# A change to a kernel

A Trainium2 kernel in Tile for eight cores. Each change is traced through the code before it is run; then its result is given, and at the end why.

## The inputs

From the reference program:

~~~python
D_MODEL = 2048
BATCH = 1
SEQ = 128
DEPTH = 1
DEC_BATCH = 1
DEC_SEQ = 512
PAST_LEN = 256
GRID_W = 64
N_HEADS_A = 8
HEAD_K = 128
HEAD_V = 128
WIDTH_A = N_HEADS_A * HEAD_V
N_GROUPS_B = 8
GROUP_C = 128
WIDTH_B = N_GROUPS_B * GROUP_C
MIX_WIDTH = WIDTH_A + WIDTH_B
SGU_CHUNK = 128
DELTA_CHUNK = 64
SHORT_CONV = 5
FFN_CONV = 3
D_FF = 5632
N_MOD = 6
EPS = 1e-6
QK_WIDTH = N_HEADS_A * HEAD_K
QKV_WIDTH = 2 * QK_WIDTH + WIDTH_A
IN_OFFSETS = (QKV_WIDTH, QKV_WIDTH + WIDTH_A, QKV_WIDTH + WIDTH_A + 2 * N_HEADS_A,
              QKV_WIDTH + WIDTH_A + 4 * N_HEADS_A, QKV_WIDTH + WIDTH_A + 4 * N_HEADS_A + WIDTH_B)
P_IN = QKV_WIDTH + WIDTH_A + 4 * N_HEADS_A + 2 * WIDTH_B
kernel_name = "hybrid_gdn_gmlp_flow_step"
_first_inputs = setup_float32
_narrow_inputs = setup_float32
~~~

The reference program's inputs, by name, type and shape, before any split over the cores:

~~~text
x_prompt: bfloat16 [1, 128, 2048]
x_sample: bfloat16 [1, 512, 2048]
state_fwd: bfloat16 [1, 1, 8, 128, 128]
state_bwd: bfloat16 [1, 1, 8, 128, 128]
c: bfloat16 [1, 2048]
c_ctx: bfloat16 [2048]
w_ada: bfloat16 [1, 2048, 12288]
b_ada: bfloat16 [1, 12288]
norm1_w: bfloat16 [1, 2048]
w_in: bfloat16 [1, 2048, 6176]
conv_a_w: bfloat16 [1, 1, 5, 3072]
a_log: bfloat16 [1, 2, 8]
dt_bias: bfloat16 [1, 2, 8]
gdn_norm_w: bfloat16 [1, 128]
sgu_norm_w: bfloat16 [1, 1024]
sgu_w: bfloat16 [1, 8, 128, 128]
sgu_b: bfloat16 [1, 8, 128]
w_out: bfloat16 [1, 2048, 2048]
norm2_w: bfloat16 [1, 2048]
w_up: bfloat16 [1, 2048, 11264]
ffn_conv_w: bfloat16 [1, 3, 3, 11264]
ffn_conv_b: bfloat16 [1, 11264]
w_down: bfloat16 [1, 5632, 2048]
final_norm_w: bfloat16 [2048]
~~~

## The kernel

This version passes the check below. Parts that the changes do not touch are left out, as marked.

~~~python
from collections import deque
import ml_dtypes
import numpy as np
import concourse.bass as bass
from concourse import mybir
F32 = mybir.dt.float32
BF = mybir.dt.bfloat16
A = mybir.AluOpType
AF = mybir.ActivationFunctionType
AX = mybir.AxisListType.X
SP = {mybir.EngineType.SP}
ALLC = ("core_a", "core_b", "hbm")
GROUPS = [list(range(8))]
D = 2048
KT = 16
EPS = 1e-6
FF = 704
LEVELS = (1, 2, 4, 8, 16, 32, 64)
def input_shard_spec():
    return {
        "c": (None, ALLC),
        "c_ctx": (ALLC,),
# ... lines 23 to 37 left out
    ident = (p == f).astype(np.float32)
# ... lines 39 to 60 left out
def kernel(tc, ins, outs):
    nc = tc.nc
    te, ve, se, po, sy = nc.tensor, nc.vector, nc.scalar, nc.gpsimd, nc.sync
    def exchange(out, src, stream=None, **pat):
        with tc.collective(replica_groups=GROUPS, shared_outs=[out], sems=1, stream=stream) as cc:
            (recv,) = cc.sems
            inc = cc.remote_dma_broadcast_einops(out, src, remote_sem=recv, **pat)
            cc.wait_inc(recv, inc, acquire=[out])
    def gather(out, src, pattern="R p f -> S p R f", stream=None):
        exchange(out, src, stream, repeat=pattern)
    def alltoall(out, src, pattern="R p S f -> S p R f", stream=None):
        exchange(out, src, stream, rearrange=pattern)
    pid = nc.partition_id()
# ... lines 74 to 79 left out
    bg = bg_cm.__enter__()
    ps_cm = tc.psum_pool(name="ps", bufs=4)
    psp = ps_cm.__enter__()
    def at(kb, shape, dt, name, bufs=1):
        return bg.tile(shape, dt, name=name, offset=int(kb * 1024), bufs=bufs)
    def bank(tag="f", dt=F32):
        return psp.tile([128, 512 if dt == F32 else 1024], dt, name="ps_" + tag, tag=tag)
    ca = per.tile([128, 256], BF, name="ca")
    sy.dma_start(out=ca[:], in_=ca_d[:, :])
    ident, ones = ca[:, 0:128], ca[:, 128:256]
    stA, stB, stC, stD = (per.tile([128, 128], BF, name="st" + n) for n in "ABCD")
    for st_ in (stB, stA, stD, stC):
        ve.memset(st_[:], 0.0)
    def rows(ap):
        return ap.rearrange("(a p) -> a p", p=128)
    se.dma_start(out=stB[0:2, :], in_=rows(ins["c_ctx"][:]))
    se.dma_start(out=stB[2:4, :], in_=rows(ins["c"][0, :]))
    se.dma_start(out=stA[0:96, :], in_=rows(ins["b_ada"][0, :]))
    se.dma_start(out=stA[96:112, :], in_=rows(ins["norm1_w"][0, :]))
    se.dma_start(out=stA[112:114, :], in_=rows(ins["norm2_w"][0, :]))
    se.dma_start(out=stA[114:116, :], in_=rows(ins["final_norm_w"][:]))
# ... lines 101 to 105 left out
    wab = per.tile([128, KT, 32], BF, name="wab")
    NCB = 256 + 512 + 7 * 128
    cb = per.tile([128, NCB], BF, name="cb")
# ... lines 109 to 111 left out
    adb = per.tile([128, 2, 2], BF, name="adb")
# ... lines 113 to 115 left out
    st0 = per.tile([128, 2, 128], BF, name="st0")
    sguw = per.tile([128, 128], BF, name="sguw")
    sgub = per.tile([1, 128], BF, name="sgub")
    snw = per.tile([128, 128], BF, name="snw")
    xo = per.tile([128, 5, 256], BF, name="xo")
    ada2 = [at(56 + 8 * q, [128, 2, 2048], BF, f"ada2_{q}") for q in range(4)]
    wo = at(100, [128, KT, 256], BF, "wo")
    def load_x(i):
        sy.dma_start(out=xt[i][:], in_=ins["x_prompt"][0] if i == 0 else ins["x_sample"][0, (i - 1) * 128 : i * 128, :])
    def load_w(dst, col):
        sy.dma_start(out=dst, in_=w_in[:, :, bass.ds(col + pid * 128, 128)])
    mhalf = per.tile([128, 1], F32, name="mhalf")
    po.memset(mhalf[:], -0.5)
    epst = per.tile([128, 1], F32, name="epst")
    po.memset(epst[:], EPS)
    def rsqrt(out, src):
        return po.tensor_tensor(out, src, mhalf[0 : out.shape[0], :].to_broadcast([out.shape[0], out.shape[-1]]), op=A.pow)
    def rsqrt_act(out, src, scale):
        return se.activation(out, src, AF.Abs_reciprocal_sqrt, scale=scale, bias=epst[0 : out.shape[0], :])
    with tc.manual_schedule(engines=SP):
# ... lines 136 to 142 left out
    csil = per.tile([128, 2, 2], BF, name="csil")
# ... lines 144 to 146 left out
    colA = per.tile([128, 128], F32, name="colA")
    mods = per.tile([128, 96, 2], F32, name="mods")
    def ada_mm(wtile, lo, n, pm):
        for t in range(n):
            for k in range(2):
                te.matmul(
                    pm[:, (lo + t) * 2 : (lo + t) * 2 + 2],
                    lhsT=wtile[:, k, t * 128 : (t + 1) * 128],
                    rhs=csil[:, k, :],
                    start=k == 0,
                    stop=k == 1,
                )
    def mod_sum(lo, n, rec):
        o = mods[:, lo : lo + n].rearrange("p t v -> p (t v)")
        ve.tensor_reduce(o, rec.rearrange("p r f -> p f r"), axis=AX, op=A.add)
        ve.tensor_tensor(
            mods[:, lo : lo + n],
            mods[:, lo : lo + n],
            colA[:, lo : lo + n].unsqueeze(2).to_broadcast([128, n, 2]),
            op=A.add,
        )
    ssx = per.tile([128, 6], F32, name="ssx")
    rsx = per.tile([128, 6], F32, name="rsx")
    hT = at(0, [128, KT, 640], BF, "hT")
    hflat = hT[:].rearrange("p k t -> p (k t)")
    def ss_act(i, a, b, c):
        se.activation(hflat[:, i * D + a : i * D + b], xt[i][:, a:b], AF.Square, accum_out=ssx[:, c : c + 1])
    def ss_dve(i, a, b, c):
        ve.scalar_tensor_tensor(
            hflat[:, i * D + a : i * D + b], xt[i][:, a:b], 1.0, xt[i][:, a:b], A.mult, A.mult, accum_out=ssx[:, c : c + 1]
        )
    def rstd_x(i):
        ve.tensor_scalar(rsx[:, i : i + 1], ssx[:, i : i + 1], 1.0 / D, EPS, A.mult, A.add)
        rsqrt(rsx[:, i : i + 1], rsx[:, i : i + 1])
    def scale_x(i):
        ve.tensor_scalar(xt[i][:], xt[i][:], rsx[:, i : i + 1], None, A.mult)
    first = per.tile([1, 1], BF, name="first")
    first_f = per.tile([1, 1], F32, name="first_f")
    a1 = per.tile([128, 16, 2], F32, name="a1")
# ... lines 186 to 188 left out
    with tc.manual_schedule(engines={mybir.EngineType.DVE, mybir.EngineType.Activation}):
# ... lines 190 to 214 left out
    with tc.manual_schedule(engines=SP):
        load_w(wq[:, 1], 1024)
        sy.dma_start(out=wab[:], in_=w_in[:, :, 4096:4128])
        sy.dma_start(out=cb[:], in_=cb_d[:, :])
        sy.dma_start(out=adb[:, 0, :], in_=ins["a_log"][0].rearrange("d h -> (d h)").partition_broadcast(128))
        sy.dma_start(out=adb[:, 1, :], in_=ins["dt_bias"][0].rearrange("d h -> (d h)").partition_broadcast(128))
# ... lines 221 to 224 left out
        sy.dma_start(out=stD[15:16, :], in_=ins["gdn_norm_w"][:, :])
# ... lines 226 to 230 left out
        sy.dma_start(out=snw[:], in_=ins["sgu_norm_w"][0].partition_broadcast(128))
        sy.dma_start(out=sguw[:], in_=ins["sgu_w"][0, 0])
        sy.dma_start(out=sgub[:], in_=ins["sgu_b"][0])
        load_w(wt[:, 1], 3072)
        load_w(wu[:], 4128)
        sy.dma_start(out=st0[:, 0, :], in_=ins["state_fwd"][0, 0, 0])
        sy.dma_start(out=st0[:, 1, :], in_=ins["state_bwd"][0, 0, 0])
# ... lines 238 to 240 left out
        sy.dma_start(out=xo[:, 0, :], in_=ins["x_prompt"][0, :, bass.ds(pid * 256, 256)])
# ... lines 242 to 252 left out
        sy.dma_start(out=stC[90:99, h * 64 : h * 64 + 64], in_=fcw[:, bass.ds(base + 640 + pid * FF, 64)])
# ... lines 254 to 272 left out
    CH = (0, 1, 4, 2, 3)
    GR = ((0, 1), (1, 3), (3, 5))
# ... lines 275 to 278 left out
    ZT = []
# ... lines 280 to 290 left out
    XX = at(47.5, [128, 5, 2, 256], BF, "XX")
# ... lines 292 to 294 left out
    def small(name, dt=F32, shape=(128, 5, 2)):
        return per.tile(list(shape), dt, name=name)
    zm = per.tile([128, 7, 2, 128], BF, name="zm")
    wabs = per.tile([128, KT, 4], BF, name="wabs")
    abt = per.tile([128, 5, 4], F32, name="abt")
# ... lines 300 to 305 left out
    E = per.tile([128, 5, 4, 128], BF, name="E")
    colB = per.tile([128, 16], F32, name="colB")
    gnw = per.tile([128, 1], F32, name="gnw")
# ... lines 309 to 317 left out
    ja = per.tile([128, 128], BF, name="ja")
    jk = per.tile([128, 128], BF, name="jk")
    colC = per.tile([128, 110], F32, name="colC")
    i32 = per.tile([128, 32], BF, name="i32")
    m2 = per.tile([128, 128], F32, name="m2")
    mo = per.tile([128, 4, 2, 2], F32, name="mo")
    a2 = per.tile([128, 2, 2], F32, name="a2")
    sg = per.tile([128, 5, 128], BF, name="sg")
    gsv = at(149, [128, 5, 128], BF, "gsv")
    uT = at(150.25, [128, 640], BF, "uT")
    sst = per.tile([128, 5], F32, name="sst")
    rsv = per.tile([128, 5], F32, name="rsv")
    ssr = per.tile([128, 8, 5], F32, name="ssr")
    swT = per.tile([128, 128], BF, name="swT")
    obT = per.tile([128, 640], BF, name="obT")
    svn = at(152.75, [128, 5, 128], BF, "svn")
    idf = per.tile([128, 128], F32, name="idf")
    sso = per.tile([128, 5], F32, name="sso")
    rso = per.tile([128, 5], F32, name="rso")
    oaS = [per.tile([128, n], BF, name=f"oaS{q}") for q, n in enumerate((128, 256, 256))]
    og = per.tile([128, 5, 128], BF, name="og")
    Sb = per.tile([128, 2, 4, 128], BF, name="Sb")
    sto = per.tile([128, 2, 128], BF, name="sto")
    xoT = at(42.25, [128, 2, 640], BF, "xoT")
    nth = [0]
    def scratch():
        nth[0] += 1
        return at(44 + nth[0] % 3, [128, 256], F32, f"th{nth[0]}")
    def silu2(dst, src, n):
        for a in range(0, n, 256):
            b = min(n, a + 256)
            th = scratch()
            se.activation(th[:, 0 : b - a], src[:, a:b], AF.Tanh, scale=0.5)
            ve.scalar_tensor_tensor(dst[:, a:b], th[:, 0 : b - a], 1.0, src[:, a:b], A.add, A.mult)
    fills = deque()
    def fill(n):
        while n > 0 and fills:
            fills.popleft()()
            n -= 1
    def fill_project(w, evac_s, evac_p):
        box = {}
        def sample(k):
            if k == 0:
                box["s"] = bank("f")
            for kk in (k, k + 1):
                te.matmul(
                    box["s"][:], lhsT=w[:, kk, :], rhs=hT[:, kk, 128:640], start=kk == 0, stop=kk == KT - 1
                )
            if k == KT - 2:
                evac_s(box["s"][:])
        def prompt(k):
            if k == 0:
                box["p"] = bank("f")
            for kk in range(k, k + 8):
                te.matmul(
                    box["p"][:, 0:128], lhsT=w[:, kk, :], rhs=hT[:, kk, 0:128], start=kk == 0, stop=kk == KT - 1
                )
            if k == KT - 8:
                evac_p(box["p"][:, 0:128])
# ... lines 377 to 379 left out
    def fill_tokmajor(w, evac):
# ... lines 381 to 394 left out
        return [[lambda i=i, k=k: piece(i, k) for i in c for k in (0, 8)] for c in ((0,), (1, 2, 3, 4))]
    def conv_in(j):
        p_, s_ = fill_project(
            wq[:, j],
            lambda p: se.copy(xpad[:, j, 134:646], p),
            lambda p: ve.tensor_copy(xpad[:, j, 2:130], p),
        )
        fills.extend(p_ + s_)
    def conv5(dst, i, j):
        off = 0 if i == 0 else 132 + (i - 1) * 128
        for s in range(5):
            te.matmul(
                dst, lhsT=xpad[:, j, off + s : off + s + 128], rhs=dconv[:, j * 5 + s, :], start=s == 0, stop=s == 4
            )
    def cols(ap, m, par):
        return ap.rearrange("p (b t m) -> p b t m", t=2, m=m)[:, :, par, :]
    def cols2(ap, m, par):
        return ap.rearrange("p d (b t m) -> p d b t m", t=2, m=m)[:, :, :, par, :]
    def compact(ap, m):
        return ap.rearrange("p d (b m) -> p d b m", m=m)
    def ATt(i, d):
        return E[:, i, 2 * d, :]
    def XT(i, d):
        return XX[:, CH.index(i), d, (1 - d) * 128 : (1 - d) * 128 + 128]
    ET = mybir.EngineType
# ... lines 420 to 481 left out
    def conv_kq(c):
        i = CH[c]
        pc = bank("g")
        conv5(pc[:, 0:128], i, 0)
        conv5(pc[:, 128:256], i, 1)
        silu2(kq[:, i, :], pc, 256)
# ... lines 488 to 509 left out
    def norm_a(g):
        lo, hi = GR[g]
        for c in range(lo, hi):
            i = CH[c]
            se.activation(ja[:], kq[:, i, 0:128], AF.Square, accum_out=ssq[:, c, 0:1])
            ve.scalar_tensor_tensor(
                jk[:], kq[:, i, 128:256], 1.0, kq[:, i, 128:256], A.mult, A.mult, accum_out=ssq[:, c, 1:2]
            )
        rg = rqk[:, lo:hi].rearrange("p c a -> p (c a)")
        ve.tensor_scalar(rg, ssq[:, lo:hi].rearrange("p c a -> p (c a)"), 4.0 * EPS, None, A.add)
        return rsqrt(rg, rg)
    def norm_b(g):
        for c in range(*GR[g]):
            i = CH[c]
            ve.tensor_scalar(kn[:, i, :], kq[:, i, 128:256], rqk[:, c, 1:2], None, A.mult)
            ve.tensor_scalar(qn[:, i, :], kq[:, i, 0:128], rqk[:, c, 0:1], 128.0**-0.5, A.mult, A.mult)
            pT = bank("g", BF)
            te.transpose(pT[:, 0:128], qn[:, i, :], ident)
            te.transpose(pT[:, 128:256], kn[:, i, :], ident)
            se.copy(kqT[:, i, :], pT[:, 0:256])
    def norm_c(g):
        for c in range(*GR[g]):
            i = CH[c]
            pG = bank("g")
            te.matmul(pG[:, 0:256], lhsT=kqT[:, i, 128:256], rhs=kqT[:, i, :], start=True, stop=True)
            Ei = E[:, i].rearrange("p (d f) t -> p d (f t)", f=2)
            ve.tensor_tensor(Ei, pG[:, 0:256].unsqueeze(1).to_broadcast([128, 2, 256]), Ei, op=A.mult)
    conv_in(2)
    def conv_v(cs):
        p = bank("f")
        for n, i in enumerate(cs):
            conv5(p[:, n * 128 : (n + 1) * 128], i, 2)
        silu2(vv[:, cs[0] : cs[-1] + 1].rearrange("p c e -> p (c e)"), p, 128 * len(cs))
    fills.extend([lambda: conv_v((0,)), lambda: conv_v((1, 2)), lambda: conv_v((3, 4))])
    box2 = {}
    def ada_piece(q, h):
        if q == 0 and h == 0:
            box2["pm"] = bank("f")
        for t in range(8 * h, 8 * h + 8):
            for k in range(2):
                o = (q * 16 + t) * 2
                te.matmul(
                    box2["pm"][:, o : o + 2],
                    lhsT=ada2[q][:, k, t * 128 : (t + 1) * 128],
                    rhs=csil[:, k, :],
                    start=k == 0,
                    stop=k == 1,
                )
        if q == 3 and h == 1:
            ve.tensor_copy(m2[:], box2["pm"][:, 0:128])
    fills.extend([lambda q=q, h=h: ada_piece(q, h) for q in range(4) for h in range(2)])
    kdec = at(136, [128, 5, 2, 128], BF, "kdec")
# ... lines 562 to 564 left out
    def kbgs(g):
        for c in range(*GR[g]):
            for d in range(2):
                i = CH[c]
                po.tensor_scalar(kbg[:, i, d, :], kn[:, i, :], beg[:, i, d : d + 1], 0.0, A.mult, A.add)
    wup = {}
    def operands(c):
        i = CH[c]
        for d in range(2):
            po.tensor_scalar(vb[:, i, d, :], vv[:, i, :], beta[:, i, d : d + 1], 0.0, A.mult, A.add)
            po.tensor_scalar(kdec[:, i, d, :], kn[:, i, :], kdx[:, i, d : d + 1], 0.0, A.mult, A.add)
            if i:
                po.tensor_scalar(qdec[:, i, d, :], qn[:, i, :], egc[:, i, d : d + 1], 0.0, A.mult, A.add)
    def modulation():
        box2["mr2"] = at(20, [128, 8, 128], F32, "mr2")
        gather(box2["mr2"][:], m2[:])
        wup_src = ins["w_up"][0].rearrange("(t p) n -> p t n", p=128)
        for j in (3, 0, 1, 2):
            w_ = wup[j] = at(56 + 11 * j, [128, 4, 1408], BF, f"wup{j}")
            for o, c, n in ((0, 0, FF), (768, 5632, 640), (FF, 6272, 64)):
                sy.dma_start(
                    out=w_[:, :, o : o + n], in_=wup_src[:, 4 * j : 4 * j + 4, bass.ds(c + pid * FF, n)]
                )
    def ffn_conv_cols():
        pC_ = bank("g", BF)
        te.transpose(pC_[:, 0:128], stC[:], ident)
        ve.tensor_copy(colC[:], pC_[:, 0:110])
        for q in range(4):
            ve.tensor_copy(i32[32 * q : 32 * q + 32, :], ident[32 * q : 32 * q + 32, 32 * q : 32 * q + 32])
    fills.append(modulation)
    def evac_g(sl, p):
        n = (sl.stop - sl.start) * 128
        silu2(sg[:, sl].rearrange("p c e -> p (c e)"), p, n)
    def evac_sv(sl, p):
        se.activation(gsv[:, sl].rearrange("p c e -> p (c e)"), p, AF.Gelu_apprx_tanh)
        for i in range(sl.start, sl.stop):
            se.activation(ja[:], gsv[:, i, :], AF.Square, accum_out=sst[:, i : i + 1])
    def after_sv():
        gather(ssr[:], sst[:], stream="s")
    for part_ in fill_tokmajor(wt[:, 0], evac_sv):
        fills.extend(part_)
    fills.append(after_sv)
    g_p, g_s = fill_tokmajor(wt[:, 1], evac_g)
    u_p, u_s = fill_project(
        wu,
        lambda p: se.activation(uT[:, 128:640], p, AF.Gelu_apprx_tanh),
        lambda p: se.activation(uT[:, 0:128], p, AF.Gelu_apprx_tanh),
    )
# ... lines 613 to 639 left out
    def merge_b(li, m, g, p1):
# ... lines 641 to 660 left out
        XS = XX[:, lo:hi].rearrange("p c d (s f) -> p (c d) s f", s=2)
# ... lines 662 to 669 left out
    def sgu_a():
        ve.tensor_reduce(rsv[:], ssr[:].rearrange("p r f -> p f r"), axis=AX, op=A.add)
        ve.tensor_scalar(rsv[:], rsv[:], 1.0 / 1024, EPS, A.mult, A.add)
        rsqrt(rsv[:], rsv[:])
        pw_ = bank("f", BF)
        te.transpose(pw_[:, 0:128], sguw[:], ident)
        ve.tensor_copy(swT[:], pw_[:, 0:128])
    def sgu_b(ch):
        pmx = bank("f")
        n = len(ch) * 128
        c0 = ch[0] * 128
        for q, i in enumerate(ch):
            ve.scalar_tensor_tensor(svn[:, i, :], gsv[:, i, :], rsv[:, i : i + 1], snw[:], A.mult, A.mult)
            o = pmx[:, q * 128 : q * 128 + 128]
            te.matmul(o, lhsT=svn[:, i, :], rhs=swT[:], start=True, stop=False)
            te.matmul(o, lhsT=ones[0:1, :], rhs=sgub[:], start=False, stop=True)
        ve.tensor_tensor(obT[:, c0 : c0 + n], pmx[:, 0:n], uT[:, c0 : c0 + n], op=A.mult)
# ... lines 687 to 689 left out
    SETS = ((0, 128, 0), (128, 256, 1), (384, 256, 1))
    def out_mm(chunks, lo):
        po_ = bank("g")
        for c, i in enumerate(chunks):
            o = po_[:, c * 128 : (c + 1) * 128]
            n = 0
            for d in range(2):
                s = i - 1 if d == 0 else 4 - i
                if i > 0:
                    sb = st0[:, d, :] if s == 0 else Sb[:, d, s, :]
                    te.matmul(o, lhsT=qdT[:, i, d, :], rhs=sb, start=n == 0, stop=False)
                    n += 1
                te.matmul(o, lhsT=ATt(i, d), rhs=vn[:, i, d, :], start=n == 0, stop=d == 1)
                n += 1
            se.activation(ja[:], o, AF.Square, accum_out=sso[:, lo + c : lo + c + 1])
        return po_
    def out_gate(po_, chunks, lo):
        for c, i in enumerate(chunks):
            ve.scalar_tensor_tensor(
                og[:, lo + c, :], po_[:, c * 128 : (c + 1) * 128], rso[:, lo + c : lo + c + 1], sg[:, i, :], A.mult, A.mult
            )
    def out_a(chunks, lo):
        po_ = out_mm(chunks, lo)
        hi = lo + len(chunks)
        rsqrt_act(rso[:, lo:hi], sso[:, lo:hi], 1.0 / 128)
        out_gate(po_, chunks, lo)
    def out_b(chunks, lo, dst):
        pto = bank("g", BF)
        for c, i in enumerate(chunks):
            te.transpose(pto[:, c * 128 : (c + 1) * 128], og[:, lo + c, :], ident)
        ve.tensor_scalar(dst, pto[:, 0 : len(chunks) * 128], gnw[:], None, A.mult)
# ... lines 721 to 723 left out
    xm = [per.tile([128, 2, n], BF, name=f"xm{q}") for q, n in enumerate((130, 256, 256))]
    rsB, h2, sqs, wbanks, ssgs = {}, {}, {}, {}, {}
    def ob_part(si):
        N = SETS[si][1]
        for t in range(2):
            pb = wbanks[si, t] = bank("f")
            for r in range(8):
                te.matmul(
                    pb[:, 0:N], lhsT=wo[:, 8 + r, t * 128 : (t + 1) * 128], rhs=obg[si][:, r], start=r == 0, stop=False
                )
    def oa_part(si):
        c0, N, v = SETS[si]
        for t in range(2):
            pb = wbanks[si, t]
            for r in range(8):
                te.matmul(
                    pb[:, 0:N], lhsT=wo[:, r, t * 128 : (t + 1) * 128], rhs=oaG[si][:, r, :], start=False, stop=r == 7
                )
            xc = x1[:, t, c0 : c0 + N]
            ve.scalar_tensor_tensor(xc, pb[:, 0:N], mo[:, 0, t, v : v + 1], xoT[:, t, c0 : c0 + N], A.mult, A.add)
            if t == 0:
                se.mul(xm[si][:, t, 0:N], xc, a2[:, t, v : v + 1])
            else:
                ve.tensor_scalar(xm[si][:, t, 0:N], xc, a2[:, t, v : v + 1], None, A.mult)
        M = N + 2 if si == 0 else N
        h2[si] = at((154, 116.25, 108)[si], [128, 8, 2, M], BF, f"h2_{si}")
        gather(
            h2[si][:].rearrange("p r t f -> p r (t f)"),
            xm[si][:].rearrange("p t f -> p (t f)"),
            stream=("b", "a", "b")[si],
        )
        sqs[si] = at((148.5, 146.5, 147.5)[si], [128, 2, N], BF, f"sq{si}")
        se.activation(sqs[si][:], x1[:, :, c0 : c0 + N], AF.Square)
    def rstd_gather(si):
        nt = SETS[si][1] // 128
        pss = bank("g")
        for c in range(nt):
            for t in range(2):
                te.matmul(
                    pss[:, c : c + 1],
                    lhsT=sqs[si][:, t, c * 128 : (c + 1) * 128],
                    rhs=ones[:, 0:1],
                    start=t == 0,
                    stop=t == 1,
                )
        ssl = per.tile([128, nt], F32, name=f"ssl{si}")
        se.copy(ssl[:], pss[:, 0:nt])
        ssgs[si] = per.tile([128, 8, nt], F32, name=f"ssg{si}")
        gather(ssgs[si][:], ssl[:], stream=("s", "s", None)[si])
    def rstd_bcast(si):
        nt = SETS[si][1] // 128
        rsl = per.tile([128, nt], F32, name=f"rsl{si}")
        ve.tensor_reduce(rsl[:], ssgs[si][:].rearrange("p r f -> p f r"), axis=AX, op=A.add)
        rsqrt_act(rsl[:], rsl[:], 1.0 / D)
        pbc = bank("g")
        for c in range(nt):
            te.matmul(
                pbc[:, c * 128 : (c + 1) * 128],
                lhsT=rsl[:, c : c + 1].to_broadcast([128, 128]),
                rhs=idf[:],
                start=True,
                stop=True,
            )
        rsB[si] = at((34.5, 52.5, 53.5)[si], [128, nt * 128], F32, f"rsB{si}")
        ve.tensor_copy(rsB[si][:], pbc[:, 0 : nt * 128])
    biasC = per.tile([128, 11, 2], F32, name="biasC")
    padsP = at(158.25, [128, 11, 130], BF, "padsP")
    pd = {}
    def pgrid(ct):
        return pd["s"][:, ct, :].rearrange("p (r f) -> p r f", r=10)
    ORDER = (4, 9, 10, 0, 1, 2, 3, 5, 6, 7, 8)
    cnt = [0]
    def wcols(k, ct):
        o = ct * 128 if ct < 5 else 640 if ct == 10 else 768 + (ct - 5) * 128
        return wup[k // 4][:, k % 4, o : o + 128]
    def up(si, ct):
        N = SETS[si][1]
        M = N + 2 if si == 0 else N
        ps_ = bank("f" if ct % 2 else "g")
        for k in range(KT):
            te.matmul(
                ps_[:, 0:M], lhsT=wcols(k, ct), rhs=h2[si][:, k // 2, k % 2, :], start=k == 0, stop=k == KT - 1
            )
        cnt[0] += 1
        if si == 0:
            ve.tensor_copy(biasC[:, ct, :], ps_[:, 128:130])
            ts = at(169.25 + 0.5 * (cnt[0] % 4), [128, 128], F32, f"ts{cnt[0]}")
        else:
            ts = at(100 + cnt[0] % 4, [128, 256], F32, f"ts{cnt[0]}")
        ve.tensor_tensor(ts[:], ps_[:, 0:N], rsB[si][:], op=A.mult)
        if si == 0:
            se.activation(padsP[:, ct, 1:129], ts[:], AF.Identity, bias=biasC[:, ct, 0:1])
        else:
            se.activation(
                pgrid(ct)[:, 4 * si - 3 : 4 * si + 1, 1:65],
                ts[:].rearrange("p (r f) -> p r f", r=4),
                AF.Identity,
                bias=biasC[:, ct, 1:2],
            )
    dgp = at(24, [128, 11, 9, 32], BF, "dgp")
    pfills = deque()
    def pfill(n):
        while n > 0 and pfills:
            pfills.popleft()()
            n -= 1
    def diag(ct):
        if ct < 10:
            w_ = colC[:, 0:90].rearrange("p (h t c) -> p h t c", h=2, c=5)[:, ct // 5, :, ct % 5]
        else:
            w_ = colC[:, 90:99]
        po.tensor_tensor(
            dgp[:, ct],
            i32[:].unsqueeze(1).to_broadcast([128, 9, 32]),
            w_.unsqueeze(2).to_broadcast([128, 9, 32]),
            op=A.mult,
        )
    pfills.extend([lambda ct=ct: diag(ct) for ct in range(11)])
    def bcol(blocks, name):
        b = per.tile([128, 4], F32, name=name)
        def row(i):
            for cg, ct in blocks[i]:
                po.tensor_copy(
                    b[32 * cg : 32 * cg + 32, i : i + 1], colC[32 * i : 32 * i + 32, 99 + ct : 100 + ct]
                )
        pfills.extend([lambda i=i: row(i) for i in range(4)])
        return b
    TAIL = (
# ... lines 851 to 855 left out
    GATE = tuple(tuple((j, j) for j in range(4)) for _ in range(4))
    VAL = tuple(tuple((j, 5 + j) for j in range(4)) for _ in range(4))
# ... lines 858 to 860 left out
    held = deque()
    def slot(g, li, n=0):
        p1 = merge_a(li, LEVELS[li], g)
        flush()
        held.append((li, LEVELS[li], g, p1))
        fill(n)
    def flush():
        while held:
            merge_b(*held.popleft())
# ... lines 870 to 891 left out
    decays(3)
    fill(1)
    flush()
    kbgs(2)
    decays(4)
    norm_c(2)
    slot(0, 2, 2)
    for n, (g, li) in enumerate(
        ((1, 0), (2, 0), (0, 3), (1, 1), (2, 1), (0, 4), (1, 2), (2, 2), (0, 5), (1, 3), (2, 3), (0, 6), (1, 4))
    ):
        slot(g, li, 2 if n < 3 else 3)
        if 3 <= n <= 7:
            operands(n - 3)
        if n == 10:
            mod_sum(32, 64, box2["mr2"][:])
            ve.tensor_copy(mo[:], mods[:, 32:96].rearrange("p (m t) v -> p m t v", m=4)[:, :, bass.ds(pid * 2, 2), :])
            ve.scalar_tensor_tensor(
                a2[:], mo[:, 2], 1.0, colA[:, 112:114].unsqueeze(2).to_broadcast([128, 2, 2]), A.add, A.mult
            )
            ve.tensor_copy(xm[0][:, :, 128:130], mo[:, 1])
    for d in range(2):
        pv = bank("g")
# ... lines 914 to 916 left out
        else:
            se.copy(vn[:, 0, d, :], pv[:, 0:128])
    fill(max(0, len(fills) - n_late))
    slot(2, 4)
    pP = out_mm((0,), 0)
    ve.tensor_scalar(rso[:, 0:1], sso[:, 0:1], 1.0 / 128, EPS, A.mult, A.add)
    rsqrt(rso[:, 0:1], rso[:, 0:1])
    sgu_a()
    slot(1, 5, 2)
    out_gate(pP, (0,), 0)
    out_b((0,), 0, oaS[0][:])
    oaG[0] = at(162, [128, 8, 128], BF, "oaG0")
    gather(oaG[0][:], oaS[0][:], stream="a")
    sgu_b((0,))
    obg[0] = at(164.25, [128, 8, 128], BF, "obg0")
    gather(obg[0][:], obT[:, 0:128], stream="s")
    slot(2, 5, 2)
    for i in CH[1:]:
        pQ = bank("g", BF)
        for d in range(2):
            te.transpose(pQ[:, d * 128 : d * 128 + 128], qdec[:, i, d, :], ident)
        se.copy(qdT[:, i].rearrange("p d t -> p (d t)"), pQ[:, 0:256])
    slot(1, 6, 2)
    slot(2, 6, 2)
    flush()
    fill(99)
    pfill(11)
    sgu_b((1, 2, 3, 4))
    for t in range(2):
        px = bank("f", BF)
        for i in range(5):
            te.transpose(px[:, i * 128 : (i + 1) * 128], xo[:, i, t * 128 : (t + 1) * 128], ident)
        ve.tensor_copy(xoT[:, t, :], px[:, 0:640])
    for i in CH[1:]:
        pw = bank("g")
        for d in range(2):
            te.matmul(pw[:, d * 128 : d * 128 + 128], lhsT=kbg[:, i, d, :], rhs=XT(i, d), start=True, stop=True)
        se.mul(nwT[:, i].rearrange("p d t -> p (d t)"), pw[:, 0:256], -1.0)
    obgs = at(108, [128, 8, 512], BF, "obgs")
    obg[1], obg[2] = obgs[:, :, 0:256], obgs[:, :, 256:512]
    gather(obgs[:], obT[:, 128:640])
    ve.tensor_copy(idf[:], ident)
    for s in range(4):
        pvs = []
        for d in range(2):
            i = 1 + s if d == 0 else 4 - s
            sb = st0[:, d, :] if s == 0 else Sb[:, d, s, :]
            pv = bank("g")
            pvs.append(pv)
            te.matmul(pv[:, 0:128], lhsT=XT(i, d), rhs=vb[:, i, d, :], start=True, stop=False)
            te.matmul(pv[:, 0:128], lhsT=nwT[:, i, d, :], rhs=sb, start=False, stop=True)
            if d == 0:
                ve.tensor_copy(vn[:, i, d, :], pv[:, 0:128])
            else:
                se.copy(vn[:, i, d, :], pv[:, 0:128])
        if s < 3:
            for d in range(2):
                i = 1 + s if d == 0 else 4 - s
                te.matmul(pvs[d][:, 128:256], lhsT=kdec[:, i, d, :], rhs=vn[:, i, d, :], start=True, stop=True)
            for f32 in range(2):
                for d in range(2):
                    i = 1 + s if d == 0 else 4 - s
                    sf = st0[:, d, :] if s == 0 else Sf[:, d, :]
                    o = Sf[:, d, :] if f32 else Sb[:, d, s + 1, :]
                    ve.scalar_tensor_tensor(o, sf, egl[:, i, d : d + 1], pvs[d][:, 128:256], A.mult, A.add)
        if s == 1:
            ob_part(0)
            oa_part(0)
            rstd_gather(0)
    rsqrt_act(first_f[:], epst[0:1, :], 1.0)
    out_a((1, 2), 1)
    out_b((1, 2), 1, oaS[1][:])
    oaG[1] = at(124.25, [128, 8, 256], BF, "oaG1")
    gather(oaG[1][:], oaS[1][:], stream="a")
    out_a((3, 4), 3)
    out_b((3, 4), 3, oaS[2][:])
    oaG[2] = at(30.5, [128, 8, 256], BF, "oaG2")
    gather(oaG[2][:], oaS[2][:], stream="b")
    pvs = []
    for d in range(2):
# ... lines 997 to 1000 left out
    po.memset(pads[:, :, 0:66], 0.0)
    po.memset(pads[:, :, 594:660], 0.0)
    po.memset(pads[:, :, 65:659].rearrange("p c (r f) -> p c r f", f=66)[:, :, :, 0:2], 0.0)
    rstd_bcast(0)
    pfill(99)
    for ct in ORDER[:3]:
        up(0, ct)
    ob_part(1)
    oa_part(1)
    for ct in ORDER[3:5]:
        up(0, ct)
    rstd_gather(1)
    ob_part(2)
    oa_part(2)
    for ct in ORDER[5:8]:
        up(0, ct)
    rstd_gather(2)
    for ct in ORDER[8:]:
        up(0, ct)
    ordered.__exit__(None, None, None)
    str_ = at(149, [128, 8, 256], BF, "str")
    gather(str_[:], sto[:].rearrange("p d e -> p (d e)"), stream="s")
    for d in range(2):
        sy.dma_start(out=outs[2 + d][0, 0].rearrange("h k e -> k h e"), in_=str_[:, :, d * 128 : d * 128 + 128])
    wdn = at(0, [128, 6, D], BF, "wdn")
    wd = ins["w_down"][0]
    for n, b in enumerate((0, 1, 2, 4)):
        sy.dma_start(out=wdn[32 * n : 32 * n + 32, 4, :], in_=wd[512 + 32 * b : 544 + 32 * b, :])
    for n, b in enumerate((3, 5)):
        sy.dma_start(out=wdn[32 * n : 32 * n + 32, 5, :], in_=wd[512 + 32 * b : 544 + 32 * b, :])
    for i in range(4):
        for j in range(4):
            sy.dma_start(
                out=wdn[32 * j : 32 * j + 32, i, :], in_=wd[128 * j + 32 * i : 128 * j + 32 * i + 32, :]
            )
    CS = ((0, 128), (128, 192), (320, 320))
    actT = at(45, [128, 6, 640], BF, "actT")
    def conv(blocks, si):
        pcs = [bank("f") for _ in range(4)]
        order = [(i, cg, ct) for i in range(4) for cg, ct in blocks[i]]
        r0, nr = ((1, 0), (0, 3), (3, 5))[si]
        for tap in range(9) if si else range(3, 6):
            dy, dx = tap // 3, tap % 3
            for i, cg, ct in order:
                r = slice(32 * i, 32 * i + 32)
                te.matmul(
                    pcs[i][32 * cg : 32 * cg + 32, 0 : CS[si][1]],
                    lhsT=dgp[r, ct, tap, :],
                    rhs=pgrid(ct)[r, r0 + dy : r0 + dy + nr, dx : dx + 64] if si else padsP[r, ct, dx : dx + 128],
                    start=tap == (0 if si else 3),
                    stop=tap == (8 if si else 5),
                    tile_position=(32 * i, 32 * cg),
                    skip_group_check=True,
                )
        return pcs
    gts = {}
    def conv_tail(si):
        c0, N = CS[si]
        pcs = conv(TAIL, si)
        base = (165.25, 116.25, 119.25)[si]
        u_ = N / 512
        gtl = at(base + 4 * u_, [128, 2, N], BF, f"gtl{si}")
        gt5 = [at(base + (6 + q) * u_, [128, N], BF, f"gt5{si}_{q}") for q in range(2)]
        c = slice(c0, c0 + N)
        for i in range(4):
            src = pcs[i][:, 0:N]
            if i < 2:
                se.activation(gtl[64:96, i, :], src[0:32], AF.Silu, bias=bT[0:32, i : i + 1])
                se.activation(gt5[i][96:128, :], src[32:64], AF.Silu, bias=bT[32:64, i : i + 1])
            else:
                se.activation(gt5[i - 2][64:96, :], src[0:32], AF.Silu, bias=bT[0:32, i : i + 1])
        for i in range(4):
            src = pcs[i][:, 0:N]
            if i < 2:
                ve.scalar_tensor_tensor(
                    actT[32 * i : 32 * i + 32, 4, c], src[64:96], bT[64:96, i : i + 1], gtl[64:96, i, :], A.add, A.mult
                )
            else:
                o = actT[64:128, 4, c] if i == 2 else actT[0:64, 5, c]
                ve.scalar_tensor_tensor(
                    o, src[64:128], bT[64:128, i : i + 1], gt5[i - 2][64:128, :], A.add, A.mult
                )
    def conv_gate(si):
        c0, N = CS[si]
        gts[si] = at((165.25, 116.25, 119.25)[si], [128, 4, N], BF, f"gts{si}")
        pcs = conv(GATE, si)
        for i in range(4):
            se.activation(gts[si][:, i, :], pcs[i][:, 0:N], AF.Silu, bias=bG[:, i : i + 1])
    def conv_val(si):
        c0, N = CS[si]
        pcs = conv(VAL, si)
        for i in range(4):
            ve.scalar_tensor_tensor(
                actT[:, i, c0 : c0 + N], pcs[i][:, 0:N], bV[:, i : i + 1], gts[si][:, i, :], A.add, A.mult
            )
    KORD = (4, 5, 0, 1, 2, 3)
    DOWN = (
        (0, 128, ((0, 128),)),
        (128, 192, ((0, 96), (96, 96))),
        (320, 192, ((0, 96), (96, 96))),
        (512, 128, ((0, 128),)),
    )
    def down(g, tags="fg"):
        c0, N, _ = DOWN[g]
        part = at((161.25, 124.5, 62, 74)[g], [128, 16, N], BF, f"part{g}")
        for t in range(16):
            ps_ = bank(tags[t % 2])
            for n, k in enumerate(KORD):
                kk = 64 if k == 5 else 128
                te.matmul(
                    ps_[:, 0:N],
                    lhsT=wdn[0:kk, k, t * 128 : (t + 1) * 128],
                    rhs=actT[0:kk, k, c0 : c0 + N],
                    start=n == 0,
                    stop=n == 5,
                )
            if t % 2:
                se.copy(part[:, t, :], ps_[:, 0:N])
            else:
                ve.tensor_copy(part[:, t, :], ps_[:, 0:N])
        rec = at((165.25, 56, 68, 78)[g], [128, 8, 2 * N], BF, f"rec{g}")
        alltoall(rec[:], part[:].rearrange("p (s t) f -> p s (t f)", s=8))
        return rec
    def finish_tokens(g, rec):
        c0, N, tiles = DOWN[g]
        v = 1 if c0 else 0
        x2 = at((132, 133, 134.5, 136)[g], [128, 2, N], F32, f"x2_{g}")
        sq2 = at((137, 137.5, 138.25, 139)[g], [128, 2, N], BF, f"sq2_{g}")
        xf = at((139.5, 140, 140.75, 141.5)[g], [128, 2, N], BF, f"xf_{g}")
        for t in range(2):
            pr = bank("fg"[t])
            for r in range(8):
                te.matmul(
                    pr[:, 0:N], lhsT=ident, rhs=rec[:, r, t * N : t * N + N], start=r == 0, stop=r == 7
                )
            ve.scalar_tensor_tensor(
                x2[:, t, :], pr[:, 0:N], mo[:, 3, t, v : v + 1], x1[:, t, c0 : c0 + N], A.mult, A.add
            )
            se.mul(xf[:, t, :], x2[:, t, :], colA[:, 114 + t : 115 + t])
            se.activation(sq2[:, t, :], x2[:, t, :], AF.Square)
        nt = len(tiles)
        ysd = at((142, 142.75, 144, 145.25)[g], [128, nt, 258], BF, f"ysd{g}")
        if nt > 1:
            ve.memset(ysd[96:128], 0.0)
        pz = bank("g")
        for q, (o, n) in enumerate(tiles):
            py = bank("f", BF)
            for t in range(2):
                te.transpose(py[0:n, t * 128 : t * 128 + 128], xf[:, t, o : o + n], ident)
            for t in range(2):
                te.matmul(
                    pz[0:n, q : q + 1], lhsT=sq2[:, t, o : o + n], rhs=ones[:, 0:1], start=t == 0, stop=t == 1
                )
            se.copy(ysd[0:n, q, 0:256], py[0:n, 0:256])
            ve.tensor_copy(ysd[0:n, q, 256:257], pz[0:n, q : q + 1])
            ve.tensor_tensor(ysd[0:n, q, 257:258], pz[0:n, q : q + 1], ysd[0:n, q, 256:257], op=A.subtract)
        yr = at((108, 82, 90.5, 112.5)[g], [128, 8, nt * 258], BF, f"yr{g}")
        gather(yr[:], ysd[:].rearrange("p q f -> p (q f)"))
        yv = yr[:].rearrange("p r (q f) -> p r q f", q=nt)
        rsy = per.tile([128, nt], F32, name=f"rsy{g}")
        for q, (o, n) in enumerate(tiles):
            ve.tensor_reduce(rsy[:, q : q + 1], yv[:, :, q, 256:258], axis=mybir.AxisListType.XY, op=A.add)
        rsqrt_act(rsy[:], rsy[:], 1.0 / D)
        for q, (o, n) in enumerate(tiles):
            yo = at(24 + 4 * ((g * 2 + q) % 3), [128, 8, 256], BF, f"yo{g}_{q}")
            ve.tensor_scalar(yo[0:n, 0:5], yv[0:n, 0:5, q, 0:256], rsy[0:n, q : q + 1], None, A.mult)
            se.mul(yo[0:n, 5:8], yv[0:n, 5:8, q, 0:256], rsy[0:n, q : q + 1])
            dst = outs[1][0, c0 + o - 128 : c0 + o - 128 + n, :] if c0 else outs[0][0]
            sy.dma_start(out=dst, in_=yo[0:n].rearrange("p r f -> p (r f)"))
    rstd_bcast(1)
    for n, ct in enumerate(ORDER):
        up(1, ct)
        if n == 2:
            conv_tail(0)
        if n == 4:
            conv_gate(0)
        if n == 6:
            conv_val(0)
    rstd_bcast(2)
    for n, ct in enumerate(ORDER):
        up(2, ct)
        if n == 1:
            conv_tail(1)
        if n == 3:
            conv_gate(1)
        if n == 5:
            conv_val(1)
        if n == 7:
            conv_tail(2)
        if n == 9:
            conv_gate(2)
    recs = [down(0, "gg")]
    conv_val(2)
    recs.append(down(1, "gg"))
    finish_tokens(0, recs[0])
    recs.append(down(2))
    finish_tokens(1, recs[1])
    recs.append(down(3))
    finish_tokens(2, recs[2])
    finish_tokens(3, recs[3])
    ps_cm.__exit__(None, None, None)
    bg_cm.__exit__(None, None, None)
    per_cm.__exit__(None, None, None)
~~~

## The check

Each version is built for the chip and then run in the instruction-level simulator with its race detector on. The run must end, and the outputs must be finite and agree with the reference within bounds. A version can fail by a data race, a semaphore race, a deadlock, NaN or inf, wrong values, a read of memory that it has not written, or a refusal by the build. The simulator fills memory that was never written with NaN and refuses most reads of bytes that still belong to an earlier tile. Tile gives a tile its slot at its first write; tiles of one tag take their slots in the order in which the code first writes them, while other ready work may be reordered; a deadlock over slots is found when the kernel is built.

## Change 1, to the kernel above

~~~diff
--- before.py
+++ after.py
@@ -534,13 +534,11 @@
             te.matmul(pG[:, 0:256], lhsT=kqT[:, i, 128:256], rhs=kqT[:, i, :], start=True, stop=True)
             Ei = E[:, i].rearrange("p (d f) t -> p d (f t)", f=2)
             ve.tensor_tensor(Ei, pG[:, 0:256].unsqueeze(1).to_broadcast([128, 2, 256]), Ei, op=A.mult)
-    conv_in(2)
     def conv_v(cs):
         p = bank("f")
         for n, i in enumerate(cs):
             conv5(p[:, n * 128 : (n + 1) * 128], i, 2)
         silu2(vv[:, cs[0] : cs[-1] + 1].rearrange("p c e -> p (c e)"), p, 128 * len(cs))
-    fills.extend([lambda: conv_v((0,)), lambda: conv_v((1, 2)), lambda: conv_v((3, 4))])
     box2 = {}
     def ada_piece(q, h):
         if q == 0 and h == 0:
@@ -592,6 +590,8 @@
         for q in range(4):
             ve.tensor_copy(i32[32 * q : 32 * q + 32, :], ident[32 * q : 32 * q + 32, 32 * q : 32 * q + 32])
     fills.append(modulation)
+    conv_in(2)
+    fills.extend([lambda: conv_v((0,)), lambda: conv_v((1, 2)), lambda: conv_v((3, 4))])
     def evac_g(sl, p):
         n = (sl.stop - sl.start) * 128
         silu2(sg[:, sl].rearrange("p c e -> p (c e)"), p, n)
@@ -810,7 +810,7 @@
             ts = at(169.25 + 0.5 * (cnt[0] % 4), [128, 128], F32, f"ts{cnt[0]}")
         else:
             ts = at(100 + cnt[0] % 4, [128, 256], F32, f"ts{cnt[0]}")
-        ve.tensor_tensor(ts[:], ps_[:, 0:N], rsB[si][:], op=A.mult)
+        ins_ = ve.tensor_tensor(ts[:], ps_[:, 0:N], rsB[si][:], op=A.mult)
         if si == 0:
             se.activation(padsP[:, ct, 1:129], ts[:], AF.Identity, bias=biasC[:, ct, 0:1])
         else:
@@ -820,6 +820,7 @@
                 AF.Identity,
                 bias=biasC[:, ct, 1:2],
             )
+        return ins_.ins
     dgp = at(24, [128, 11, 9, 32], BF, "dgp")
     pfills = deque()
     def pfill(n):
@@ -900,11 +901,22 @@
         ((1, 0), (2, 0), (0, 3), (1, 1), (2, 1), (0, 4), (1, 2), (2, 2), (0, 5), (1, 3), (2, 3), (0, 6), (1, 4))
     ):
         slot(g, li, 2 if n < 3 else 3)
-        if 3 <= n <= 7:
-            operands(n - 3)
+        if 5 <= n <= 9:
+            operands(n - 5)
         if n == 10:
-            mod_sum(32, 64, box2["mr2"][:])
-            ve.tensor_copy(mo[:], mods[:, 32:96].rearrange("p (m t) v -> p m t v", m=4)[:, :, bass.ds(pid * 2, 2), :])
+            own = bass.ds(pid * 2, 2)
+            ve.tensor_reduce(
+                mo[:].rearrange("p m t v -> p m (t v)"),
+                box2["mr2"][:].rearrange("p r (m f) -> p m f r", m=4)[:, :, bass.ds(pid * 4, 4), :],
+                axis=AX,
+                op=A.add,
+            )
+            ve.tensor_tensor(
+                mo[:],
+                mo[:],
+                colA[:, 32:96].rearrange("p (m t) -> p m t", m=4)[:, :, own].unsqueeze(3).to_broadcast([128, 4, 2, 2]),
+                op=A.add,
+            )
             ve.scalar_tensor_tensor(
                 a2[:], mo[:, 2], 1.0, colA[:, 112:114].unsqueeze(2).to_broadcast([128, 2, 2]), A.add, A.mult
             )
@@ -938,24 +950,25 @@
         se.copy(qdT[:, i].rearrange("p d t -> p (d t)"), pQ[:, 0:256])
     slot(1, 6, 2)
     slot(2, 6, 2)
+    fill(max(0, len(fills) - 6))
     flush()
-    fill(99)
-    pfill(11)
-    sgu_b((1, 2, 3, 4))
     for t in range(2):
         px = bank("f", BF)
         for i in range(5):
             te.transpose(px[:, i * 128 : (i + 1) * 128], xo[:, i, t * 128 : (t + 1) * 128], ident)
         ve.tensor_copy(xoT[:, t, :], px[:, 0:640])
+    ve.tensor_copy(idf[:], ident)
     for i in CH[1:]:
         pw = bank("g")
         for d in range(2):
             te.matmul(pw[:, d * 128 : d * 128 + 128], lhsT=kbg[:, i, d, :], rhs=XT(i, d), start=True, stop=True)
         se.mul(nwT[:, i].rearrange("p d t -> p (d t)"), pw[:, 0:256], -1.0)
+    ob_part(0)
+    oa_part(0)
+    rstd_gather(0)
+    pfill(11)
     obgs = at(108, [128, 8, 512], BF, "obgs")
     obg[1], obg[2] = obgs[:, :, 0:256], obgs[:, :, 256:512]
-    gather(obgs[:], obT[:, 128:640])
-    ve.tensor_copy(idf[:], ident)
     for s in range(4):
         pvs = []
         for d in range(2):
@@ -969,6 +982,7 @@
                 ve.tensor_copy(vn[:, i, d, :], pv[:, 0:128])
             else:
                 se.copy(vn[:, i, d, :], pv[:, 0:128])
+        fill(2)
         if s < 3:
             for d in range(2):
                 i = 1 + s if d == 0 else 4 - s
@@ -979,16 +993,22 @@
                     sf = st0[:, d, :] if s == 0 else Sf[:, d, :]
                     o = Sf[:, d, :] if f32 else Sb[:, d, s + 1, :]
                     ve.scalar_tensor_tensor(o, sf, egl[:, i, d : d + 1], pvs[d][:, 128:256], A.mult, A.add)
-        if s == 1:
-            ob_part(0)
-            oa_part(0)
-            rstd_gather(0)
-    rsqrt_act(first_f[:], epst[0:1, :], 1.0)
-    out_a((1, 2), 1)
+        fill(1)
+        if s == 2:
+            sgu_b((1, 2, 3, 4))
+            gather(obgs[:], obT[:, 128:640])
+            rsqrt_act(first_f[:], epst[0:1, :], 1.0)
+    rstd_bcast(0)
+    p1_ = out_mm((1, 2), 1)
+    rsqrt_act(rso[:, 1:3], sso[:, 1:3], 1.0 / 128)
+    p2_ = out_mm((3, 4), 3)
+    rsqrt_act(rso[:, 3:5], sso[:, 3:5], 1.0 / 128)
+    out_gate(p1_, (1, 2), 1)
+    up(0, ORDER[0])
     out_b((1, 2), 1, oaS[1][:])
     oaG[1] = at(124.25, [128, 8, 256], BF, "oaG1")
     gather(oaG[1][:], oaS[1][:], stream="a")
-    out_a((3, 4), 3)
+    out_gate(p2_, (3, 4), 3)
     out_b((3, 4), 3, oaS[2][:])
     oaG[2] = at(30.5, [128, 8, 256], BF, "oaG2")
     gather(oaG[2][:], oaS[2][:], stream="b")
@@ -1001,20 +1021,19 @@
     po.memset(pads[:, :, 0:66], 0.0)
     po.memset(pads[:, :, 594:660], 0.0)
     po.memset(pads[:, :, 65:659].rearrange("p c (r f) -> p c r f", f=66)[:, :, :, 0:2], 0.0)
-    rstd_bcast(0)
-    pfill(99)
-    for ct in ORDER[:3]:
+    pfill(4)
+    for ct in ORDER[1:5]:
         up(0, ct)
     ob_part(1)
     oa_part(1)
-    for ct in ORDER[3:5]:
-        up(0, ct)
+    up(0, ORDER[5])
     rstd_gather(1)
+    up(0, ORDER[6])
     ob_part(2)
     oa_part(2)
-    for ct in ORDER[5:8]:
-        up(0, ct)
+    up(0, ORDER[7])
     rstd_gather(2)
+    pfill(99)
     for ct in ORDER[8:]:
         up(0, ct)
     ordered.__exit__(None, None, None)
@@ -1024,15 +1043,22 @@
         sy.dma_start(out=outs[2 + d][0, 0].rearrange("h k e -> k h e"), in_=str_[:, :, d * 128 : d * 128 + 128])
     wdn = at(0, [128, 6, D], BF, "wdn")
     wd = ins["w_down"][0]
-    for n, b in enumerate((0, 1, 2, 4)):
-        sy.dma_start(out=wdn[32 * n : 32 * n + 32, 4, :], in_=wd[512 + 32 * b : 544 + 32 * b, :])
-    for n, b in enumerate((3, 5)):
-        sy.dma_start(out=wdn[32 * n : 32 * n + 32, 5, :], in_=wd[512 + 32 * b : 544 + 32 * b, :])
-    for i in range(4):
-        for j in range(4):
-            sy.dma_start(
-                out=wdn[32 * j : 32 * j + 32, i, :], in_=wd[128 * j + 32 * i : 128 * j + 32 * i + 32, :]
-            )
+    def load_wdn(after):
+        def load(k, p, n, row):
+            x = sy.dma_start(out=wdn[p : p + n, k, :], in_=wd[row : row + n, :])
+            tc.add_manual_dep(
+                x.ins,
+                after.name,
+                mybir.DependencyInfo(mybir.DependencyClass.Sync, mybir.DependencyReason.DATA),
+                reason="behind the exchanges",
+            )
+        for n, b in enumerate((0, 1, 2, 4)):
+            load(4, 32 * n, 32, 512 + 32 * b)
+        for n, b in enumerate((3, 5)):
+            load(5, 32 * n, 32, 512 + 32 * b)
+        for i in range(4):
+            for j in range(4):
+                load(i, 32 * j, 32, 128 * j + 32 * i)
     CS = ((0, 128), (128, 192), (320, 320))
     actT = at(45, [128, 6, 640], BF, "actT")
     def conv(blocks, si):
@@ -1097,13 +1123,16 @@
     DOWN = (
         (0, 128, ((0, 128),)),
         (128, 192, ((0, 96), (96, 96))),
-        (320, 192, ((0, 96), (96, 96))),
-        (512, 128, ((0, 128),)),
+        (320, 256, ((0, 128), (128, 128))),
+        (576, 64, ((0, 64),)),
     )
-    def down(g, tags="fg"):
+    parts, recs = {}, {}
+    def down(g, t0, t1, tags="fg"):
         c0, N, _ = DOWN[g]
-        part = at((161.25, 124.5, 62, 74)[g], [128, 16, N], BF, f"part{g}")
-        for t in range(16):
+        if t0 == 0:
+            parts[g] = at((161.25, 124.5, 62, 78)[g], [128, 16, N], BF, f"part{g}")
+        part = parts[g]
+        for t in range(t0, t1):
             ps_ = bank(tags[t % 2])
             for n, k in enumerate(KORD):
                 kk = 64 if k == 5 else 128
@@ -1118,15 +1147,21 @@
                 se.copy(part[:, t, :], ps_[:, 0:N])
             else:
                 ve.tensor_copy(part[:, t, :], ps_[:, 0:N])
-        rec = at((165.25, 56, 68, 78)[g], [128, 8, 2 * N], BF, f"rec{g}")
-        alltoall(rec[:], part[:].rearrange("p (s t) f -> p s (t f)", s=8))
-        return rec
-    def finish_tokens(g, rec):
+        if t1 == 16:
+            rec = recs[g] = at((165.25, 56, 70, 80)[g], [128, 8, 2 * N], BF, f"rec{g}")
+            alltoall(rec[:], part[:].rearrange("p (s t) f -> p s (t f)", s=8))
+    yrs = {}
+    def finish_a(g):
         c0, N, tiles = DOWN[g]
+        rec = recs[g]
         v = 1 if c0 else 0
-        x2 = at((132, 133, 134.5, 136)[g], [128, 2, N], F32, f"x2_{g}")
-        sq2 = at((137, 137.5, 138.25, 139)[g], [128, 2, N], BF, f"sq2_{g}")
-        xf = at((139.5, 140, 140.75, 141.5)[g], [128, 2, N], BF, f"xf_{g}")
+        x2 = at((132, 133, 134.5, 136.5)[g], [128, 2, N], F32, f"x2_{g}")
+        sq2 = at((137.5, 138, 138.75, 139.75)[g], [128, 2, N], BF, f"sq2_{g}")
+        xf = at((140, 140.5, 141.25, 142.25)[g], [128, 2, N], BF, f"xf_{g}")
+        nt = len(tiles)
+        ysd = at((142.5, 143.25, 144.5, 145.75)[g], [128, nt, 258], BF, f"ysd{g}")
+        if tiles[0][1] < 128:
+            ve.memset(ysd[64:128], 0.0)
         for t in range(2):
             pr = bank("fg"[t])
             for r in range(8):
@@ -1136,13 +1171,10 @@
             ve.scalar_tensor_tensor(
                 x2[:, t, :], pr[:, 0:N], mo[:, 3, t, v : v + 1], x1[:, t, c0 : c0 + N], A.mult, A.add
             )
-            se.mul(xf[:, t, :], x2[:, t, :], colA[:, 114 + t : 115 + t])
+            ve.tensor_scalar(xf[:, t, :], x2[:, t, :], colA[:, 114 + t : 115 + t], None, A.mult)
             se.activation(sq2[:, t, :], x2[:, t, :], AF.Square)
-        nt = len(tiles)
-        ysd = at((142, 142.75, 144, 145.25)[g], [128, nt, 258], BF, f"ysd{g}")
-        if nt > 1:
-            ve.memset(ysd[96:128], 0.0)
         pz = bank("g")
+        pys = []
         for q, (o, n) in enumerate(tiles):
             py = bank("f", BF)
             for t in range(2):
@@ -1154,22 +1186,27 @@
             se.copy(ysd[0:n, q, 0:256], py[0:n, 0:256])
             ve.tensor_copy(ysd[0:n, q, 256:257], pz[0:n, q : q + 1])
             ve.tensor_tensor(ysd[0:n, q, 257:258], pz[0:n, q : q + 1], ysd[0:n, q, 256:257], op=A.subtract)
-        yr = at((108, 82, 90.5, 112.5)[g], [128, 8, nt * 258], BF, f"yr{g}")
+        yr = yrs[g] = at((108, 84, 92.25, 112.5)[g], [128, 8, nt * 258], BF, f"yr{g}")
         gather(yr[:], ysd[:].rearrange("p q f -> p (q f)"))
-        yv = yr[:].rearrange("p r (q f) -> p r q f", q=nt)
+    def finish_b(g):
+        c0, N, tiles = DOWN[g]
+        nt = len(tiles)
+        yv = yrs[g][:].rearrange("p r (q f) -> p r q f", q=nt)
         rsy = per.tile([128, nt], F32, name=f"rsy{g}")
         for q, (o, n) in enumerate(tiles):
             ve.tensor_reduce(rsy[:, q : q + 1], yv[:, :, q, 256:258], axis=mybir.AxisListType.XY, op=A.add)
         rsqrt_act(rsy[:], rsy[:], 1.0 / D)
         for q, (o, n) in enumerate(tiles):
-            yo = at(24 + 4 * ((g * 2 + q) % 3), [128, 8, 256], BF, f"yo{g}_{q}")
+            yo = at((24, 28, 32, 24, 28, 0)[g * 2 + q - (g > 0)], [128, 8, 256], BF, f"yo{g}_{q}")
             ve.tensor_scalar(yo[0:n, 0:5], yv[0:n, 0:5, q, 0:256], rsy[0:n, q : q + 1], None, A.mult)
             se.mul(yo[0:n, 5:8], yv[0:n, 5:8, q, 0:256], rsy[0:n, q : q + 1])
             dst = outs[1][0, c0 + o - 128 : c0 + o - 128 + n, :] if c0 else outs[0][0]
             sy.dma_start(out=dst, in_=yo[0:n].rearrange("p r f -> p (r f)"))
     rstd_bcast(1)
     for n, ct in enumerate(ORDER):
-        up(1, ct)
+        x_ = up(1, ct)
+        if n == 0:
+            load_wdn(x_)
         if n == 2:
             conv_tail(0)
         if n == 4:
@@ -1187,17 +1224,26 @@
             conv_val(1)
         if n == 7:
             conv_tail(2)
-        if n == 9:
-            conv_gate(2)
-    recs = [down(0, "gg")]
+    conv_gate(2)
+    down(0, 0, 16, "gg")
     conv_val(2)
-    recs.append(down(1, "gg"))
-    finish_tokens(0, recs[0])
-    recs.append(down(2))
-    finish_tokens(1, recs[1])
-    recs.append(down(3))
-    finish_tokens(2, recs[2])
-    finish_tokens(3, recs[3])
+    tail = tc.manual_schedule(engines={ET.PE, ET.DVE, ET.Activation, ET.Pool})
+    tail.__enter__()
+    down(1, 0, 16)
+    down(2, 0, 4)
+    finish_a(0)
+    down(2, 4, 10)
+    finish_a(1)
+    down(2, 10, 16)
+    down(3, 0, 6)
+    finish_b(0)
+    finish_b(1)
+    down(3, 6, 16)
+    finish_a(2)
+    finish_a(3)
+    finish_b(2)
+    finish_b(3)
+    tail.__exit__(None, None, None)
     ps_cm.__exit__(None, None, None)
     bg_cm.__exit__(None, None, None)
     per_cm.__exit__(None, None, None)
~~~

### Trace

1. Hunks in order.
 - `conv_in(2)` and three `conv_v` closures move behind the eight `ada_piece` closures and `modulation` in the deque `fills`; touches `vv`, `xpad`, `m2`, `mr2`, `wup`, tag "f".
 - `up` returns the instruction of its multiply.
 - `operands` runs at n = 5..9; `mo` is reduced straight from `mr2` with `pid` slices.
 - `fill(99)` becomes "all but 6"; `xoT`, `idf`, `nwT`, `ob_part(0)`, `oa_part(0)`, `rstd_gather(0)`, `pfill(11)` precede the state loop; its trips call `fill(2)`, `fill(1)`; `sgu_b((1,2,3,4))` and the `obgs` gather run at s = 2.
 - `rstd_bcast(0)` and `up(0, ORDER[0])` move among the output matmuls; other `up(0, ·)` are respread.
 - `wdn` loads get a manual dependency.
 - `DOWN`, `part`, `rec`, `x2`, `sq2`, `xf`, `ysd`, `yr`, `yo` get new sizes and offsets; `finish_tokens` splits; `conv_gate(2)` moves; the end is under `manual_schedule`.

2. Does `operands` read `vv` before `conv_v` writes it? The moved group is `conv_in(2)`, 10 pieces (sample k = 0,2,..14 gives 8, prompt 2), assuming the unseen return follows those strides, plus three `conv_v`. Before, `conv_v((0,))` was 11th of this stretch; now it is 8 + 1 + 10 + 1 = 20th, the others 21st and 22nd. Printed pops up to n = 5: `fill(1)`, `slot(0,2,2)`, 2+2+2 for n = 0..2, 3+3+3 for n = 3..5, total 18. At n = 6 it is 21, at n = 7 it is 24. So chunk 0 at n = 5 needs at least two pops of this stretch in the left-out lines before `decays(3)`; n = 6 reads chunk 1, the 21st, and n = 7 chunk 4, the 22nd, which are met by the printed counts alone. `slot(0, 0)` and `slot(0, 1)` must stand in the left-out lines, since level 2 is called here, and most of the printed `slot` calls pop. The deciding count is unseen; nothing printed shows a fault.

3. Is `mr2` ready at n = 10? `modulation` is now 9th rather than 22nd, so its gather comes earlier. `wup[j]` at 56 + 11j covers 56 to 100 KiB, over `ada2` (56 to 88), whose eight pieces precede it in the deque. Whether `wq` lies in that range is in left-out lines.

4. New `mo`. `ada_piece` writes column (q*16+t)*2+v, so m has stride 32 and f = 2t+v. Core pid owns t = 2pid and 2pid+1, hence f from 4pid, four entries: `bass.ds(pid * 4, 4)` matches. The reduce input is [128,4,4,8], the output [128,4,4]. The bias is [128,4,2] broadcast to [128,4,2,2], with t at 2pid. For pid 7: f 28..31, t 14..15, in bounds. Both are SBUF operands on VectorE with three free dims, like the existing `cols2` views. Printed readers of the modulation use `mo`, not `mods[:, 32:96]`; values agree.

5. The postponed fills, at most six. The calls pop up to 2+1 at s = 0 and 2+1 at s = 1, up to six in all, so the deque is empty before `sgu_b` at s = 2 reads `uT`. Which pieces are last is left out. Could they be gate pieces, whose `silu2` scratch at 44 to 47 KiB would hit `xoT` at 42.25 to 44.75? If `u_s` (8 pieces) ends the deque, they only use Gelu into `uT`, with no scratch. The definition order g then u favours that; it is not proved.

6. Banks with a `u_s` sum open: it holds one "f" bank; `px` takes one at a time and is released by the copy; `ob_part(0)` holds two. That is at most four live of four, since slots come from a free pool. The evacuation at k = 14 comes at s = 1. In "g", `p1_`, `p2_`, the `up(0,4)` bank (ct even) and `pto` make four; `pbc` was copied out by `rstd_bcast(0)`, and `p1_` is released after `out_gate(p1_)`, which precedes `up` on VectorE. No cycle.

7. Inputs of the earlier `oa_part(0)`: `xoT` is written just above, `oaG[0]` and `obg[0]` were gathered before, `a2` and `xm[0][:, :, 128:130]` were written at n = 10. Outputs: `h2_0` at 154 to 158.06 sits past `svn` (152.75 to 154); `sq0` is 148.5 to 149, ending at `gsv`. `vb`, `nwT` and `kdec` are still read after the old place at s = 1, so they could not lie under these buffers. Only a tile read by the last six fills, such as `wu`, could; its offset is left out, and the same question stands for what lies under `dgp` (24 to 30.2).

8. Output stage. ACT writes `rso[:, 1:3]` before `out_gate(p1_)`, and `og` before `out_b`. `rsB0` is 34.5 to 35, where `oaG2` (30.5 to 34.5) ends. `up(0,4)` finds `h2[0]` gathered and `rsB[0]` written. `pfill(11)` leaves the bias rows, drained by `pfill(4)` and `pfill(99)` before `conv_tail(0)`. `idf` is written before `rstd_bcast(0)`.

9. `wdn` covers 0 to 24 KiB, over `hT` and `mr2`, both finished. The loads are traced after `up(1, 4)`; `down(0)` reads them later, with the same row map as before (k=4 from rows 512+32b, i/j swap kept). The added edge joins an SP transfer to an earlier VectorE instruction that needs nothing of `wdn`, so it closes no cycle in either sense.

10. New splits. 128+192+256+64 = 640. KiB ranges: part1 124.5–130.5, rec1 56–62, part2 62–70, rec2 70–78, part3 78–80, rec3 80–82, yr1 84–92.06, yr2 92.25–100.31, yr0 108–112.03, yr3 112.5–116.53. Those over `wup`, `ts` and `wo` come after the last `up`. gts2, gtl2 and gt5 run 119.25 to 124.25, below part1. x2 is 132–137, sq2 137.5–140, xf 140–142.5, ysd 142.5–146.25: disjoint.

11. `ysd` coverage: g1 writes rows 0..95 and g3 rows 0..63; the memset fills 64..127 first, when `tiles[0][1]` is 96 or 64. g0 and g2 write all 128 rows. The whole gather source is written. `yo` indices are 0; 1,2; 3,4; 5; the last, at 0, lies on `wdn`, finished with `down(3, 6, 16)`. Output rows are 0–192, 192–448 and 448–512.

12. Ordered tail: each alltoall is sent before the `finish_a` that reads it, and each gather before its `finish_b`; all cores run one order. `parts[g]` is set at t0 = 0 and `recs[g]` at t1 = 16, both before use. `conv_gate(2)` fills `gts[2]` before `conv_val(2)`. The `xf` multiply on VectorE takes SBUF data and a [128,1] scalar.

13. No fault is found in the printed lines. The riskiest new read is `vv` at n = 5, two pops short unless earlier slots pop; next is the placement under the late fills, closed only if they are `u_s` pieces clear of 24–30 and 44. Both rest on left-out lines; the visible arithmetic is consistent, so a pass is forecast.

Verdict before the run: it passes the check (chance of passing: 66 in 100).

### Result

The version passed the check.

## Why change 1 passed

A near version deadlocked:

~~~text
concourse.bass_interp.DeadlockException: Deadlock detected!
Tile ps_f_4466 (needed by I-4467, InstMatmult from kernel.py::1139) is waiting for a slot of tag 'f' of pool 'ps' (bufs=4); all of that tag's slots are held by ps_f_4383, ps_f_4399, ps_f_4415, ps_f_4450.
Tile part3_4382 (needed by I-4398, InstTensorCopy from kernel.py::1147) is waiting for a slot of tag 'offset=75776 bytes=2048 bufs=1 align_bytes=32' of pool 'bg' (bufs=1); live tiles on the bytes of that tag's free slots: rec2_4377.
If the tiles on a line above must be live at the same time, raise bufs= for their tag or give some of them another tag.
[cut]
~~~

From that version to this one:

~~~diff
--- before.py
+++ after.py
@@ -902,6 +902,6 @@
     ):
         slot(g, li, 2 if n < 3 else 3)
-        if 3 <= n <= 7:
-            operands(n - 3)
+        if 5 <= n <= 9:
+            operands(n - 5)
         if n == 10:
             own = bass.ds(pid * 2, 2)
@@ -1131,5 +1131,5 @@
         c0, N, _ = DOWN[g]
         if t0 == 0:
-            parts[g] = at((161.25, 124.5, 62, 74)[g], [128, 16, N], BF, f"part{g}")
+            parts[g] = at((161.25, 124.5, 62, 78)[g], [128, 16, N], BF, f"part{g}")
         part = parts[g]
         for t in range(t0, t1):
@@ -1161,5 +1161,5 @@
         nt = len(tiles)
         ysd = at((142.5, 143.25, 144.5, 145.75)[g], [128, nt, 258], BF, f"ysd{g}")
-        if nt > 1:
+        if tiles[0][1] < 128:
             ve.memset(ysd[64:128], 0.0)
         for t in range(2):
~~~

The place most easily broken is the pair `rec2` and `part3` in the ordered tail. The new `DOWN` gives group 2 a width of 256, so `rec2` is 8 x 512 x 2 = 8192 bytes at 70 KiB and ends at 78. `part3` is 16 x 64 x 2 = 2048 bytes. `down(3, 0, 6)` writes `part3` before `finish_a(2)` reads `rec2`, so both are live together. Offset 78 starts `part3` where `rec2` ends, and 80 follows for `rec3`.

The near version had 74: the message's 75776 bytes, inside 70 to 78. I-4398, a copy into `part3` (line 1147 is the `se.copy`, so by the numbering the one for t = 1), waits for `rec2`. `rec2` is freed only after the matmuls of `finish_a(2)`, which `tail` puts behind `down(3, 6, 16)` on TensorE. Without the copies, the banks of t = 0, 2, 4 and 6 fill tag 'f', and the matmul for t = 8 (I-4467) has no slot. The cycle closes at build. The other two edits touch neither `part3` nor `rec2`. Of these, the new memset test mends a fault that the deadlock hid: with `nt > 1`, group 3 got no memset, and its gather would have sent rows 64 to 127 of `ysd3` unwritten. The run does not show whether the later `operands` were needed.

Before change 1, `part3` also sat at 74, but `rec2` began at 68 with 6144 bytes and ended there; and `finish_tokens(2, ...)` had no ordered tail in front. The rule, that a tile waits for live tiles on its bytes, comes from the message; the order comes from the code.

On a chip. No chip run of this version is shown, and a pass in the simulator leaves that open.

The trace in hindsight. At least two details are false, and neither of these bears on the verdict. Step 8 has ACT write `og`, but `out_gate` writes it on VectorE; the order it gives holds. Step 7 says that only tiles read by the last six fills could lie under the early buffers, but the later `sgu_b((1, 2, 3, 4))` also reads `uT`; at 150.25 to 151.5 KiB it is clear of `sq0` and `h2_0`. Step 10 decided it: its ranges part2 62–70, rec2 70–78, part3 78–80, rec3 80–82 recount correctly and show the tiles apart. It did not say why that matters: step 12 checks sends before reads, but not that `down(3, 0, 6)` needs its slot while `rec2` is live. Step 13 names `vv` at n = 5 as the riskiest read instead. Steps 2, 3, 5 and 7 rested on left-out lines. The pass settles their doubts for the check: `vv` is written in time at n = 5, and the late fills overwrite nothing that is still needed.

To carry over. When a change resizes hand-placed tiles and also fixes the engine order, recompute each byte range and check that no tile's first write comes, in that order, before the last read of a tile on the same bytes where that read stands behind work that waits for the write.
